# A change to a kernel

A Trainium2 kernel in raw Bass. Each change is traced through the code before it is run; then its result is given, and at the end why.

## The inputs

From the reference program:

~~~python
D_MODEL = 1024
BATCH = 1
SEQ = 512
DEPTH = 2
RET_HEADS = 4
RET_QK_DIM = D_MODEL // RET_HEADS
RET_V_DIM = 2 * RET_QK_DIM
RET_QK_W = RET_HEADS * RET_QK_DIM
RET_V_W = RET_HEADS * RET_V_DIM
RET_CHUNK = 128
ROPE_BASE = 10000.0
SB_HEADS = 16
SB_DIM = 64
SB_W = SB_HEADS * SB_DIM
SB_BLOCK = 128
D_FF = 4 * D_MODEL
N_MOD = 6
EPS = 1e-6
GN_EPS = 1e-5
IN_SPLITS = (RET_QK_W, RET_QK_W, RET_V_W, RET_V_W, SB_W, SB_W, SB_W, D_MODEL, D_MODEL)
IN_W = sum(IN_SPLITS)
kernel_name = "hybrid_retention_stickbreaking_gated_block"
_drawn_inputs = setup_inputs
def setup_inputs(seed: int = 0) -> dict:
    key = jax.random.key(seed)
    ks = jax.random.split(key, 16)
    f32 = jnp.float32
    def w(k, shape, fan_in):
        return jax.random.normal(k, shape, f32) * (fan_in ** -0.5)
    def gain(k, shape):
        return 1.0 + 0.02 * jax.random.normal(k, shape, f32)
    return {
        "x": jax.random.normal(ks[0], (BATCH, SEQ, D_MODEL), f32),
        "c": jax.random.normal(ks[1], (BATCH, D_MODEL), f32),
        "norm_mix_g": gain(ks[2], (DEPTH, D_MODEL)),
        "w_in": w(ks[3], (DEPTH, D_MODEL, IN_W), D_MODEL),
        "w_ret_out": w(ks[4], (DEPTH, RET_V_W, D_MODEL), RET_V_W),
        "w_sb_out": w(ks[5], (DEPTH, SB_W, D_MODEL), SB_W),
        "w_mix_out": w(ks[6], (DEPTH, D_MODEL, D_MODEL), D_MODEL),
        "norm_mlp_g": gain(ks[7], (DEPTH, D_MODEL)),
        "w_up": w(ks[8], (DEPTH, D_MODEL, D_FF), D_MODEL),
        "w_down": w(ks[9], (DEPTH, D_FF, D_MODEL), D_FF),
        "w_ada": w(ks[10], (DEPTH, D_MODEL, N_MOD * D_MODEL), D_MODEL),
        "b_ada": 0.02 * jax.random.normal(ks[11], (DEPTH, N_MOD * D_MODEL), f32),
        "final_g": gain(ks[12], (D_MODEL,)),
    }
def setup_inputs(seed=0):
    import zlib
    import numpy as np
    out = dict(_drawn_inputs(seed))
    spreads = {}
    factors = {'norm_mix_g': 3.283, 'norm_mlp_g': 2.876, 'final_g': 2.878}
    for name, (base, spread) in spreads.items():
        noise = np.random.default_rng([zlib.crc32(name.encode()), seed]).standard_normal(out[name].shape)
        drawn = base * np.exp(spread * noise) if base else spread * noise
        out[name] = __import__('jax').numpy.asarray(drawn.astype(out[name].dtype))
    for name, factor in factors.items():
        out[name] = (out[name] * factor).astype(out[name].dtype)
    return out
~~~

## The kernel

This version passes the check below. Parts that the changes do not touch are left out, as marked.

~~~python
import math
from contextlib import ExitStack
import numpy as np
import concourse.bass as bass
# ... lines 5 to 10 stand in the diff
TB = SEQ // P
UNIT = 256
IN_W = 11264
RET_HEADS, RET_QK, RET_V = 4, 256, 512
SB_HEADS, SB_DIM = 16, 64
SB_GROUPS = SB_HEADS * SB_DIM // UNIT
D_FF = 4096
QUARTERS = D_FF // D
MODS = 6
SHIFT1, SCALE1, GATE1, SHIFT2, SCALE2, GATE2 = range(MODS)
# ... lines 21 to 29 left out
SB_OUT = GB_LAST + 1
MIX = SB_OUT + 4
MLP = MIX + 4
# ... lines 33 to 39 left out
ADA_BATCH = 4
# ... lines 41 to 43 left out
def has_ada(layer, i, batch):
    return layer < DEPTH - 1 or i < RET_LOOPS - 1 or batch == 0
ADA_STEPS = ADA_UNITS + ADA_CREDIT
LO_CREDIT = 4
OFF = [0, 512, 1024, 896]
# ... lines 49 to 55 stand in the diff
        self.eng, self.sem, self.base, self.count = eng, sem, 0, 0
    def mark(self, ins):
        ins.then_inc(self.sem, 1)
        self.count += 1
    def settle(self):
        self.eng.wait_ge(self.sem, self.base + self.count)
    def link(self, ins):
        self.mark(ins)
        self.settle()
def hybrid_trunk(nc, x, c, norm_mix_g, w_in, w_ret_out, w_sb_out, w_mix_out, norm_mlp_g,
# ... lines 66 to 68 left out
    ds = bass.ds
    EXP_LN = "natural_log_exp_and_others"
    ctx = ExitStack()
    with ctx:
        def sb(name, shape, dt=f32):
            return ctx.enter_context(nc.sbuf_tensor(name, shape, dt))
        def sem(name):
            return ctx.enter_context(nc.semaphore(name))
        x_T = sb("x_T", [P, KT, SEQ])
        h_hi = sb("h_hi", [P, KT, SEQ], f32r)
        h_lo = sb("h_lo", [P, KT, SEQ], f32r)
        y_hi = sb("y_hi", [P, KT, SEQ], f32r)
        y_lo = sb("y_lo", [P, KT, SEQ], f32r)
        ya = sb("ya", [P, KT, SEQ])
        w_raw = sb("w_raw", [P, 2, KT, UNIT])
        w_hi = sb("w_hi", [P, 4, KT, P], f32r)
        w_lo = sb("w_lo", [P, 4, KT, P], f32r)
# ... lines 86 to 91 left out
        work = sb("work", [P, WORK])
        v_hi = nc.alloc_sbuf_tensor_at("v_hi", [P, TB, RET_V], f32r, offset=work_base + 4 * V_AT)
        p_lo = nc.alloc_sbuf_tensor_at("p_lo", [P, CAUSAL], f32r, offset=work_base + 4 * P_AT)
        ident = sb("ident", [P, P])
        ones = sb("ones", [P, P])
# ... lines 97 to 99 left out
        mod = sb("mod", [P, (DEPTH * MODS + 2) * KT])
        vecs = sb("vecs", [P, 6, KT])
        c_act = sb("c_act", [P, KT])
        one_c = sb("one_c", [P, 1])
        n_scale = sb("n_scale", [P, 2 * DEPTH * KT])
        n_shift = sb("n_shift", [P, 2 * DEPTH * KT])
        eps_c = sb("eps_c", [P, 1])
        gn_eps_c = sb("gn_eps_c", [P, 1])
        def part(at, *shape):
            n = math.prod(shape)
            assert at + n <= WORK
            v = work[:, at:at + n]
            if len(shape) == 2:
                v = v.rearrange("p (a b) -> p a b", a=shape[0])
            if len(shape) == 3:
                v = v.rearrange("p (a b c) -> p a b c", a=shape[0], b=shape[1])
            return v
# ... lines 117 to 121 left out
        x_tok = ya[:, :, :].rearrange("p a b -> p (a b)").rearrange("p (t d) -> p t d", t=TB)
# ... lines 123 to 127 left out
        rope_t = part(8192, 2, SEQ)
# ... lines 129 to 135 left out
        sb_next = part(0, 3, 1024)
        sb_now = part(3072, 3, 1024)
        terms = part(6144, 2, CAUSAL)
        gate_t = part(8704, SEQ)
        sg = part(0, KT, SEQ)
# ... lines 141 to 147 stand in the diff
        def blocks(buf, i):
            return buf[:, i, :].rearrange("p (s d) -> p s d", s=TB)
# ... lines 150 to 157 stand in the diff
        ADA_BANK = RET_BANKS[2]
        def first_sum(d):
            return ada_sum[:, d % 4, :]
        def scores_of(a):
            return att_flat[:, 3 * a * SEQ:3 * a * SEQ + CAUSAL]
        rows_in, consts_in = sem("rows_in"), sem("consts_in")
        x_in, out_stored = sem("x_in"), sem("out_stored")
        first_in = [sem(f"first_in{s}") for s in range(3)]
        ada_in = [sem("ada_in0"), sem("ada_in1")]
        ada_summed, ada_turned, ada_taken = sem("ada_summed"), sem("ada_turned"), sem("ada_taken")
        first_summed, first_turned = sem("first_summed"), sem("first_turned")
        decay_in, rope_in = sem("decay_in"), sem("rope_in")
        raw_in = [sem("raw_in0"), sem("raw_in1")]
        consts_made, vecs_turned, vecs_ready = sem("consts_made"), sem("vecs_turned"), sem("vecs_ready")
        x_turned, x_ready, x_ready_dve = sem("x_turned"), sem("x_ready"), sem("x_ready_dve")
        c_sig, c_ready, ada_done, mods_ready = sem("c_sig"), sem("c_ready"), sem("ada_done"), sem("mods_ready")
        hi_ready, lo_ready = sem("hi_ready"), sem("lo_ready")
        proj_done = sem("proj_done")
# ... lines 176 to 181 stand in the diff
        moments_ready, ret_rstd_ready, ret_normed = (
            sem("moments_ready"), sem("ret_rstd_ready"), sem("ret_normed"))
        ret_turned, ret_gated, sig_ready = sem("ret_turned"), sem("ret_gated"), sem("sig_ready")
        z_done, log_ready, sp_ready = sem("z_done"), sem("log_ready"), sem("sp_ready")
        broken, weights_exp, weights_ready = sem("broken"), sem("weights_exp"), sem("weights_ready")
        sb_done, sb_half, sb_ready = sem("sb_done"), sem("sb_half"), sem("sb_ready")
        qk_now, v_now = sem("qk_now"), sem("v_now")
        gate_used, merged_sum, merged_half, merged_ready = (
            sem("gate_used"), sem("merged_sum"), sem("merged_half"), sem("merged_ready"))
        u_ready, u_half, u_split = sem("u_ready"), sem("u_half"), sem("u_split")
        y_turned, y_stored, y_stored_dve = (
            sem("y_turned"), sem("y_stored"), sem("y_stored_dve"))
        dve_own, act_own = sem("dve_own"), sem("act_own")
# ... lines 195 to 200 left out
        def _(sp):
            bias_rows = b_ada.rearrange("l (n p) -> (l n) p", p=P)
            sp.dma_start(rows[0:bias_rows.shape[0], :], bias_rows).then_inc(rows_in, 16)
            sp.dma_start(x_tok, x.rearrange("b (t p) d -> p (b t) d", p=P)).then_inc(x_in, 16)
            for n in range(ADA_FIRST):
                if n - 3 in FIRST_ON_PE:
                    sp.wait_ge(ada_done, FIRST_ON_PE.index(n - 3) + 1)
                elif n >= 3:
                    sp.wait_ge(first_summed, FIRST_ON_DVE.index(n - 3) + 1)
# ... lines 210 to 222 left out
            for layer in range(DEPTH):
# ... lines 224 to 251 left out
                def load_quarter(pair, f):
                    for m in range(4):
                        load(pair, MLP + m, wup_v[:, l1, :, ds(f * D + m * UNIT, UNIT)])
                    for m in range(4):
                        load(pair, MLP + 4 + m, wdown_v[:, l1, ds(KT * f, KT), m * UNIT:(m + 1) * UNIT])
                for f in range(QUARTERS - 1):
                    load_quarter(first + 4 * f, f)
                load_quarter(first + 4 * (QUARTERS - 1), QUARTERS - 1)
            for t in range(TB):
                sp.wait_ge(y_stored, t + 1)
                sp.wait_ge(y_stored_dve, t + 1)
                sp.dma_start(out[0, t * P:(t + 1) * P, :], x_tok[:, t, :]).then_inc(out_stored, 16)
            sp.wait_ge(out_stored, 16 * TB)
        @block.gpsimd
        def _(pool):
            pool.memset(ident[:, :], 0.0).then_inc(consts_made, 1)
            pool.memset(ones[:, :], 1.0 / D).then_inc(consts_made, 1)
# ... lines 269 to 282 left out
            pool.sem_inc(lo_ready, LO_CREDIT)
            with pool.Fori(0, UNITS // 2) as v:
                for s in range(4):
                    pool.wait_ge(hi_ready, 4 * v + s + 1)
                    for part_of in range(4):
                        ks = slice(2 * part_of, 2 * part_of + 2)
                        ins = pool.tensor_tensor(w_lo[:, s, ks, :], w_raw[:, s // 2, ks, P * (s % 2):P * (s % 2 + 1)],
                                                 w_hi[:, s, ks, :], ALU.subtract)
                    ins.then_inc(lo_ready, 1)
        @block.scalar
        def _(act):
            own = Chain(act, act_own)
# ... lines 295 to 297 left out
            act.dma_start(decay_t[40:48, 0:P], final_g.rearrange("(n p) -> n p", p=P)).then_inc(consts_in, 16)
            act.wait_ge(vecs_ready, 1)
            act.activation(c_act[:, :], vecs[:, 0, :], ACT.Sigmoid).then_inc(c_sig, 1)
# ... lines 301 to 308 stand in the diff
                    act.activation(x_T[:, k, :], att[:, k % 6, :], ACT.Copy).then_inc(x_ready, 1)
                    act.wait_ge(x_ready, k // 2 + 1)
# ... lines 311 to 351 stand in the diff
                        head = 4 * layer + 2 * i + j
                        u = 6 * j
                        for unit in (u, u + 1):
                            for half in range(2):
                                products(pair, unit, half)
# ... lines 357 to 360 left out
                        for unit in (u + 2, u + 3):
                            for half in range(2):
                                products(pair, unit, half)
                                col = UNIT * (unit - u - 2)
                                act.activation(v_hi[:, 2 * half:2 * half + 2, col:col + UNIT],
                                               proj[:, half, :].rearrange("p (a n) -> p a n", a=2),
                                               ACT.Copy).then_inc(v_half, 1)
                            for half in range(2):
                                split_weights(pair, unit + 2, half)
                        for n, j in enumerate((0, 1, 3, 2)):
                            act.wait_ge(probs_made, 4 * head + n + 1)
                            act.activation(p_hi[:, OFF[j]:OFF[j] + WID[j]], p_ret[:, OFF[j]:OFF[j] + WID[j]],
                                           ACT.Copy).then_inc(probs_half, 1)
# ... lines 374 to 406 left out
                def gate(pair, unit, half, dst, done):
# ... lines 408 to 464 left out
                for half in range(2):
                    gate(first, GB_LAST, half, sg[:, 6 + half, :], bank_free[half])
                for m in range(4):
                    for half in range(2):
# ... lines 469 to 484 stand in the diff
                            k = 2 * m + half
                            products(pair, MLP + m, half)
                            act.activation(relu_t[:, half, :], proj[:, half, :], ACT.Relu).then_inc(bank_free[half], 1)
                            act.wait_ge(u_ready, KT * (4 * layer + f) + k + 1)
# ... lines 489 to 511 stand in the diff
            pe.wait_ge(consts_made, 10)
            pe.wait_ge(rows_in, 16)
            pe.wait_ge(consts_in, 64)
            pe.transpose(att[:, 0, 0:n_rows], rows[0:n_rows, :], ident[0:n_rows, 0:n_rows])
            pe.transpose(att[:, 0, n_rows:n_rows + 6 * KT], decay_t[0:6 * KT, 0:P],
                         ident[0:6 * KT, 0:6 * KT]).then_inc(vecs_turned, 1)
# ... lines 518 to 550 left out
            def half_unit(pair, unit, j, hi, lo, tile_ready=None):
                slot = 2 * (unit % 2) + j
                pe.wait_ge(lo_ready, 4 * pair + 2 * unit + j + 1 + LO_CREDIT)
                pe.wait_ge(bank_free[j], 2 * pair + unit + 1)
                for k in range(KT):
                    if tile_ready:
                        tile_ready(k)
                    for n, (w, a) in enumerate(((w_hi, hi), (w_hi, lo), (w_lo, hi))):
                        last = pe.matmul(proj[:, j, :], w[:, slot, k, :], a[:, k, :],
                                         start=k == 0 and n == 0, stop=k == KT - 1 and n == 2)
                last.then_inc(proj_done, 1)
            def whole_unit(pair, unit, hi, lo, tile_ready=None):
                for j in range(2):
                    half_unit(pair, unit, j, hi, lo, tile_ready if j == 0 else None)
            def first_unit(pair, unit, hi, lo, tile_ready, steps):
                k0 = 0
                for step in steps:
                    for j in range(2):
                        slot = 2 * (unit % 2) + j
                        if k0 == 0:
                            pe.wait_ge(lo_ready, 4 * pair + 2 * unit + j + 1 + LO_CREDIT)
                            pe.wait_ge(bank_free[j], 2 * pair + unit + 1)
                        for k in range(k0, k0 + step):
                            if j == 0:
                                tile_ready(k)
                            for n, (w, a) in enumerate(((w_hi, hi), (w_hi, lo), (w_lo, hi))):
                                last = pe.matmul(proj[:, j, :], w[:, slot, k, :], a[:, k, :],
                                                 start=k == 0 and n == 0, stop=k == KT - 1 and n == 2)
                        if k0 + step == KT:
                            last.then_inc(proj_done, 1)
                    k0 += step
            def token_unit(pair, unit):
                slot = 2 * (unit % 2)
                pe.wait_ge(lo_ready, 4 * pair + 2 * unit + 2 + LO_CREDIT)
                for t in range(TB):
                    if t % 2 == 0:
                        pe.wait_ge(bank_free[t // 2], 2 * pair + unit + 1)
                    for k in range(KT):
                        for n, (w, a) in enumerate(((w_hi, h_hi), (w_lo, h_hi), (w_hi, h_lo))):
                            last = pe.matmul(
                                proj[:, t // 2, UNIT * (t % 2):UNIT * (t % 2 + 1)].rearrange("p (a n) -> p a n", a=2),
                                a[:, k, t * P:(t + 1) * P], w[:, slot:slot + 2, k, :],
# ... lines 593 to 615 stand in the diff
                        token_unit(pair, u + 2)
                        token_unit(pair, u + 3)
                        pe.wait_ge(qk_rotated, 2 * head + 2)
                        for j in range(TB):
# ... lines 620 to 628 left out
                        pe.wait_ge(bank_free[1], 2 * pair + u + 5)
# ... lines 630 to 641 left out
                        pe.wait_ge(ret_normed, 4 * head + TB)
# ... lines 643 to 693 left out
                def group(pair, g, at, last):
# ... lines 695 to 710 left out
                    half_unit(pair, at + 3, 1, h_hi, h_lo)
                    outputs(n + 1, 1)
                for g in range(SB_GROUPS - 1):
# ... lines 714 to 734 stand in the diff
                                      if m == half == 0 else None)
# ... lines 736 to 752 stand in the diff
            own.mark(dve.memset(eps_c[:, :], EPS))
            own.mark(dve.memset(gn_eps_c[:, :], GN_EPS))
            own.mark(dve.memset(mod[:, DEPTH * MODS * KT:(DEPTH * MODS + 2) * KT], 0.0))
            for s in range(2):
                dve.sem_inc(bank_free[s], 1)
# ... lines 758 to 762 left out
            dve.tensor_copy(vecs[:, :, :], att[:, 0, n_rows:n_rows + 6 * KT].rearrange("p (a b) -> p a b", a=6)
                            ).then_inc(vecs_ready, 1)
            dve.wait_ge(vecs_ready, 1)
            dve.wait_ge(c_sig, 1)
# ... lines 767 to 778 stand in the diff
            def weigh_rows(acc, raw, done):
                own.link(dve.tensor_scalar(acc, raw[:, 0, :], c_act[:, 0:1], None, ALU.mult))
                for k in range(1, KT):
                    ins = dve.scalar_tensor_tensor(acc, raw[:, k, :], c_act[:, k:k + 1], acc, ALU.mult, ALU.add)
                    if k < KT - 1:
                        own.link(ins)
                    else:
                        ins.then_inc(done, 1)
# ... lines 787 to 803 left out
            def scale_and_shift(layer, which):
# ... lines 805 to 809 left out
                dve.tensor_copy(n_shift[:, ds(KT * n, KT)], mod[:, ds(shift, KT)]).then_inc(mods_ready, 1)
# ... lines 811 to 813 left out
            def take_ada(layer, i, batch):
# ... lines 815 to 817 left out
                ins = dve.tensor_tensor(mod[:, at], mod[:, at], att[:, ADA_BANK, 0:2 * ADA_BATCH], ALU.add)
                ins.then_inc(ada_taken, 1)
                dve.wait_ge(ada_taken, 6 * layer + 3 * i + batch + 1)
            def products(pair, unit, half):
                dve.wait_ge(proj_done, 4 * pair + 2 * unit + half + 1)
            def taken(pair, unit, half):
# ... lines 824 to 854 stand in the diff
                        head = 4 * layer + 2 * i + h
                        u = 6 * h
                        def low_v(n):
# ... lines 858 to 862 left out
                        dve.wait_ge(rope_in, 16 * layer + 16)
                        for n in range(2):
# ... lines 865 to 872 left out
                            dve.wait_ge(bank_free[1], 2 * pair + u + n + 2)
                            dve.tensor_tensor(b, b, rot, ALU.add).then_inc(qk_rotated, 1)
# ... lines 875 to 881 left out
                        for j in (0, 1, 3, 2):
                            dve.tensor_tensor(p_ret[:, OFF[j]:OFF[j] + WID[j]], att_flat[:, OFF[j]:OFF[j] + WID[j]],
                                              decay_t[:, 0:WID[j]], ALU.mult).then_inc(probs_made, 1)
                        for n, j in enumerate((0, 1, 3, 2)):
                            dve.wait_ge(probs_half, 4 * head + n + 1)
                            ins = dve.tensor_tensor(p_lo[:, OFF[j]:OFF[j] + WID[j]], p_ret[:, OFF[j]:OFF[j] + WID[j]],
# ... lines 888 to 960 left out
                def take_qk(pair, unit):
                    taken(pair, unit, 1)
                    for part_of in (now_k, now_q):
                        ins = dve.tensor_copy(sb_now[:, part_of, :], sb_next[:, part_of, :])
                    ins.then_inc(qk_now, 1)
# ... lines 966 to 974 left out
                def group(pair, g, at, last):
                    n = 8 * layer + 2 * g
                    softplus(n)
                    for half in range(2):
                        taken(pair, at, half)
                        dve.tensor_tensor(ya[:, ds(2 * g + half, 1), :], ya[:, ds(2 * g + half, 1), :],
                                          gate_t.rearrange("p (a n) -> p a n", a=1), ALU.mult).then_inc(gate_used, 1)
# ... lines 982 to 987 left out
                    low_output(n + 1, ds(2 * g + 1, 1))
                    if not last:
                        take_v()
                for g in range(SB_GROUPS - 1):
# ... lines 992 to 998 stand in the diff
                            products(first, SB_OUT + m, half)
                            free(dve.tensor_tensor(merged_t[:, half, :], proj[:, half, :], sg[:, k, :], ALU.mult), half)
                            taken(first, SB_OUT + m, half)
                            dve.tensor_tensor(merged_t[:, half, :], merged_t[:, half, :], ya[:, k, :],
                                              ALU.add).then_inc(merged_sum, 1)
                            dve.wait_ge(merged_half, KT * layer + k + 1)
                            dve.tensor_tensor(h_lo[:, k, :], merged_t[:, half, :], h_hi[:, k, :],
                                              ALU.subtract).then_inc(merged_ready, 1)
# ... lines 1007 to 1019 stand in the diff
                                              ALU.mult).then_inc(u_ready, 1)
# ... lines 1021 to 1042 stand in the diff
    angle = inv_freq[:, None] * np.arange(SEQ, dtype=np.float32)[None, :]
    return np.stack([np.cos(angle), np.sin(angle)], axis=1).astype(np.float32)
def decay_tables():
# ... lines 1046 to 1064 left out
~~~

## The check

Each version is built for the chip and then run in the instruction-level simulator with its race detector on. The run must end, and the outputs must be finite and agree with the reference within bounds. A version can fail by a data race, a semaphore race, a deadlock, NaN or inf, wrong values, a read of memory that it has not written, or a refusal by the build. The simulator fills memory that was never written with NaN and refuses most reads of bytes that still belong to an earlier tile. The race detector takes semaphore waits and drains, with what follows from them, as order. Queue order serves between TensorE's matmuls and transposes, except in the row-tile case below; on another engine it does not order a compute instruction's write after an earlier compute instruction's read, whatever the distance. It also counts as data races, when nothing orders them, two engines on one PSUM bank and 32-partition quadrant, reads included; two matmuls from different row tiles of one tiling mode into one bank and quadrant; and two Pool instructions in which different Q7 cores both read or both write the same 16 partitions, the cores being counted from each operand's start partition. A wait on an engine's compute instruction covers its earlier compute instructions. Most reads of SBUF or PSUM bytes last written under another tensor's name are refused, padding included.

## Change 1, to the kernel above

~~~diff
--- before.py
+++ after.py
@@ -5,6 +5,7 @@
 from concourse import mybir
 P = 128
 D = 1024
+OUT_ORDER = [(t + 2 * pair, half) for pair in range(2) for half in range(2) for t in range(2)]
 SEQ = 512
 DEPTH = 2
 KT = D // P
@@ -49,7 +50,9 @@
 WID = [SEQ - P * j for j in range(TB)]
 CAUSAL = sum(WID)
 V_AT, P_AT = 2048, 6144
-BY_TILE = (1, 1, 1, 1, 1, 3)
+HALF = SEQ // 2
+HALVES = (slice(0, HALF), slice(HALF, SEQ))
+NORM_STEPS = 2 * KT
 BIG = 3.0e38
 class Chain:
     def __init__(self, eng, sem):
@@ -141,7 +144,7 @@
         merged_t = part(4096, 2, SEQ)
         relu_t = part(0, 2, SEQ)
         u_t = part(1024, 2, SEQ)
-        y_T = part(3072, KT, SEQ)
+        y_T = part(2048, KT, SEQ)
         now_k, now_v, now_q = 0, 1, 2
         def tile2(buf, i):
             return buf[:, i, :].rearrange("p (a t) -> p a t", a=2)
@@ -150,8 +153,17 @@
         proj = ctx.enter_context(nc.psum_tensor("proj", [P, 2, SEQ], f32))
         att = ctx.enter_context(nc.psum_tensor("att", [P, 6, SEQ], f32))
         att_flat = att[:, :, :].rearrange("p b n -> p (b n)")
-        at_layer = (part(6144, 2, SEQ), part(7168, SEQ), att[:, 5, :], att[:, 2:4, :])
-        at_mlp = (part(0, 2, SEQ), part(1024, SEQ), att[:, 5, :], att[:, 2:4, :])
+        at_layer = (part(6144, 2, SEQ), part(7168, SEQ))
+        at_mlp = (part(0, 2, SEQ), part(1024, SEQ))
+        TAIL_BANKS = (4, 5)
+        def rstd_of(t):
+            return att[:, t, 0:HALF]
+        def scaled(g):
+            return att[:, 2 + g % 2, 0:HALF]
+        def tail_late(j):
+            return att[:, TAIL_BANKS[j], 0:HALF]
+        def turned_out(t, half):
+            return proj[:, half, :] if t in (0, 3) else att[:, (2, 4)[t - 1] + half, :]
         RET_BANKS = [3, 4, 5, 2]
         TURNED_BANKS = [0, 1, 3, 4]
         SB_OUT_BANK = 5
@@ -176,6 +188,7 @@
         bank_free = [sem("bank_free0"), sem("bank_free1")]
         squared, sq_used, ms_done, rstd_ready = sem("squared"), sem("sq_used"), sem("ms_done"), sem("rstd_ready")
         x_normed, h_half, h_ready = sem("x_normed"), sem("h_half"), sem("h_ready")
+        tail_done, tail_added = sem("tail_done"), sem("tail_added")
         qk_rotated = sem("qk_rotated")
         scores_done, probs_ready, ret_done = sem("scores_done"), sem("probs_ready"), sem("ret_done")
         v_half, probs_made, probs_half = sem("v_half"), sem("probs_made"), sem("probs_half")
@@ -301,8 +314,11 @@
             act.preload_act_table_set(EXP_LN)
             def square(n, k, buffers):
                 if k >= 2:
-                    act.wait_ge(sq_used, 7 * n + max(2, k - 1))
-                act.activation(buffers[0][:, k % 2, :], x_T[:, k, :], ACT.Square).then_inc(squared, 1)
+                    act.wait_ge(sq_used, 8 * n + max(2, k - 1))
+                act.activation(buffers[0][:, k % 2, :], x_T[:, k, :], ACT.Square).then_inc(squared, 1 if k < 6 else 2)
+            def square_half(n, k, t, buffers):
+                act.wait_ge(sq_used, 8 * n + k - 1)
+                act.activation(buffers[0][:, k % 2, HALVES[t]], x_T[:, k, HALVES[t]], ACT.Square).then_inc(squared, 1)
             for k in range(KT):
                 if k % 2:
                     act.wait_ge(x_turned, k + 1)
@@ -311,41 +327,68 @@
                 else:
                     act.wait_ge(x_ready_dve, k // 2 + 1)
                 square(0, k, at_layer)
-            def split_weights(pair, unit, j):
+            def split_weights(pair, unit, j, part_of=None):
                 s = unit % 2
-                act.wait_ge(raw_in[s], 16 * (pair + unit // 2 + 1))
-                act.activation(w_hi[:, 2 * s + j, :, :], w_raw[:, s, :, P * j:P * (j + 1)],
-                               ACT.Copy).then_inc(hi_ready, 1)
+                if part_of != 1:
+                    act.wait_ge(raw_in[s], 16 * (pair + unit // 2 + 1))
+                ks = slice(0, KT) if part_of is None else slice(KT // 2 * part_of, KT // 2 * (part_of + 1))
+                ins = act.activation(w_hi[:, 2 * s + j, ks, :], w_raw[:, s, ks, P * j:P * (j + 1)], ACT.Copy)
+                if part_of != 0:
+                    ins.then_inc(hi_ready, 1)
             def products(pair, unit, j):
                 act.wait_ge(proj_done, 4 * pair + 2 * unit + j + 1)
-            def norm(n, buffers):
-                rstd = buffers[2]
-                act.wait_ge(ms_done, n + 1)
-                own.link(act.activation(rstd, att[:, 0, :], ACT.Ln, bias=eps_c[:, :]))
+            def added(pair, unit, half):
+                act.wait_ge(bank_free[half], 2 * pair + unit + 2)
+            def root(n, t):
+                rstd = rstd_of(t)
+                act.wait_ge(ms_done, 2 * n + t + 1)
+                own.link(act.activation(rstd, rstd, ACT.Ln, bias=eps_c[:, :]))
                 act.activation(rstd, rstd, ACT.Exp, scale=-0.5).then_inc(rstd_ready, 1)
-            def norm_affine(n, buffers, between):
-                norm(n, buffers)
-                act.wait_ge(mods_ready, n + 1)
-                normed = buffers[3]
-                for k in range(KT):
-                    act.wait_ge(x_normed, KT * n + k + 1)
-                    act.activation(h_hi[:, k, :], normed[:, k % 2, :], ACT.Identity,
-                                   bias=n_shift[:, ds(KT * n + k, 1)]).then_inc(h_half, 1)
-                    if k in between:
-                        between[k]()
+            def high_half(n, g):
+                k, t = g % KT, g // KT
+                if g == 0:
+                    act.wait_ge(mods_ready, n + 1)
+                act.wait_ge(x_normed, NORM_STEPS * n + g + 1)
+                act.activation(h_hi[:, k, HALVES[t]], scaled(g), ACT.Identity,
+                               bias=n_shift[:, ds(KT * n + k, 1)]).then_inc(h_half, 1)
+            def tail_first(n, pair, unit, buffers):
+                for j in range(2):
+                    added(pair, unit, j)
+                    square_half(n, 6 + j, 0, buffers)
+                root(n, 0)
+                act.wait_ge(tail_added, 2 * n - 1)
+                square_half(n, 6, 1, buffers)
+            def tail_second(n, buffers):
+                act.wait_ge(tail_added, 2 * n)
+                square_half(n, 7, 1, buffers)
+            def norm_tail(n, pair, unit, buffers):
+                tail_first(n, pair, unit, buffers)
+                for g in range(NORM_STEPS):
+                    high_half(n, g)
+                    if g == 3:
+                        tail_second(n, buffers)
+                    if g == 4:
+                        root(n, 1)
+                    if g in (6, 8):
+                        products(pair, unit, (g - 6) // 2)
+                    if 6 <= g < 10:
+                        split_weights(pair, unit + 2, (g - 6) // 2, g % 2)
             def sigmoid(dst, src):
                 ins = act.activation(dst, src, ACT.Sigmoid)
                 act.preload_act_table_set(EXP_LN)
                 return ins
             for layer in range(DEPTH):
                 first = layer * LAYER_PAIRS
-                act.dma_start(rope_t, rope).then_inc(rope_in, 16)
                 if layer == 0:
+                    act.dma_start(rope_t, rope).then_inc(rope_in, 16)
                     for j in range(2):
                         split_weights(first, 0, j)
-                    norm_affine(0, at_layer, {1: lambda: split_weights(first, 1, 0), 3: lambda: split_weights(first, 1, 1)})
-                else:
-                    norm_affine(2 * layer, at_layer, {1: lambda: split_weights(first, 1, 1)})
+                    for t in range(2):
+                        root(0, t)
+                    for g in range(NORM_STEPS):
+                        high_half(0, g)
+                        if g in (1, 3):
+                            split_weights(first, 1, g // 2)
                 for i in range(RET_LOOPS):
                     pair = first + RET_PAIRS * i
                     for j in range(2):
@@ -469,16 +512,15 @@
                         act.wait_ge(merged_sum, KT * layer + 2 * m + half + 1)
                         act.activation(h_hi[:, 2 * m + half, :], merged_t[:, half, :], ACT.Copy).then_inc(merged_half, 1)
                         split_weights(first, SB_OUT + m + 2, half)
-                def added(pair, unit, half):
-                    act.wait_ge(bank_free[half], 2 * pair + unit + 2)
-                for m in range(4):
+                for m in range(3):
                     for half in range(2):
                         products(first, MIX + m, half)
-                        if (m, half) != (3, 1):
-                            split_weights(first, MIX + m + 2, half)
+                        split_weights(first, MIX + m + 2, half)
                         added(first, MIX + m, half)
                         square(2 * layer + 1, 2 * m + half, at_mlp)
-                norm_affine(2 * layer + 1, at_mlp, {1: lambda: split_weights(first, MIX + 5, 1)})
+                norm_tail(2 * layer + 1, first, MIX + 3, at_mlp)
+                if layer < DEPTH - 1:
+                    act.dma_start(rope_t, rope).then_inc(rope_in, 16)
                 def up(pair, f):
                     for m in range(4):
                         for half in range(2):
@@ -489,23 +531,29 @@
                             act.activation(y_hi[:, k, :], u_t[:, half, :], ACT.Copy).then_inc(u_half, 1)
                             split_weights(pair, MLP + m + 2, half)
                 def down(pair, last):
-                    for m in range(4):
+                    for m in range(3 if last else 4):
                         for half in range(2):
                             products(pair, MLP + 4 + m, half)
-                            if not last or m < 2 or (layer < DEPTH - 1 and (m, half) != (3, 1)):
+                            if not last or m < 2 or layer < DEPTH - 1:
                                 split_weights(pair, MLP + 4 + m + 2, half)
                             if last:
                                 added(pair, MLP + 4 + m, half)
                                 square(2 * layer + 2, 2 * m + half, at_layer)
+                    if last and layer < DEPTH - 1:
+                        norm_tail(2 * layer + 2, pair, MLP + 7, at_layer)
+                    elif last:
+                        tail_first(2 * DEPTH, pair, MLP + 7, at_layer)
+                        tail_second(2 * DEPTH, at_layer)
+                        root(2 * DEPTH, 1)
                 for f in range(QUARTERS - 1):
                     up(first + 4 * f, f)
                     down(first + 4 * f, False)
                 up(first + 4 * (QUARTERS - 1), QUARTERS - 1)
                 down(first + 4 * (QUARTERS - 1), True)
-            norm(2 * DEPTH, at_layer)
-            for t in range(TB):
-                act.wait_ge(y_turned, 2 * t + 2)
-                act.activation(x_tok[:, t, SEQ:2 * SEQ], att[:, 2 * (t % 3) + 1, :], ACT.Copy).then_inc(y_stored, 1)
+            for n, (t, half) in enumerate(OUT_ORDER):
+                if n % 2 == 1:
+                    act.wait_ge(y_turned, n + 1)
+                    act.activation(x_tok[:, t, SEQ * half:SEQ * (half + 1)], turned_out(t, half), ACT.Copy).then_inc(y_stored, 1)
         @block.tensor
         def _(pe):
             n_rows = DEPTH * MODS * KT
@@ -593,23 +641,58 @@
                                 start=k == 0 and n == 0, stop=k == KT - 1 and n == 2)
                     if t % 2:
                         last.then_inc(proj_done, 1)
-            def mean_square(n, buffers):
-                pe.wait_ge(sq_used, 7 * n + 7)
-                pe.matmul(att[:, 0, :], ones[:, :], buffers[1], start=True, stop=False)
-                pe.wait_ge(squared, KT * n + KT)
-                pe.matmul(att[:, 0, :], ones[:, :], buffers[0][:, 1, :], start=False, stop=True).then_inc(ms_done, 1)
-            def normed_ready(n):
-                return lambda k: pe.wait_ge(h_ready, KT * n + k + 1)
+            def mean_square(n, t, buffers):
+                pe.wait_ge(sq_used, 8 * n + 7 + t)
+                pe.matmul(rstd_of(t), ones[:, :], buffers[1][:, HALVES[t]], start=True, stop=False)
+                pe.wait_ge(squared, 10 * n + 8 + 2 * t)
+                pe.matmul(rstd_of(t), ones[:, :], buffers[0][:, 1, HALVES[t]], start=False, stop=True).then_inc(ms_done, 1)
+            def tail_unit(n, pair, unit, hi, lo, buffers):
+                for t in range(2):
+                    for j in range(2):
+                        slot = 2 * (unit % 2) + j
+                        if t == 0:
+                            pe.wait_ge(lo_ready, 4 * pair + 2 * unit + j + 1 + LO_CREDIT)
+                            pe.wait_ge(bank_free[j], 2 * pair + unit + 1)
+                        dst = proj[:, j, HALVES[0]] if t == 0 else tail_late(j)
+                        for k in range(KT):
+                            if (t, j, k) == (1, 0, KT // 2):
+                                mean_square(n, 0, buffers)
+                            for m, (w, a) in enumerate(((w_hi, hi), (w_hi, lo), (w_lo, hi))):
+                                last = pe.matmul(dst, w[:, slot, k, :], a[:, k, HALVES[t]],
+                                                 start=k == 0 and m == 0, stop=k == KT - 1 and m == 2)
+                        last.then_inc(tail_done if t == 0 else proj_done, 1)
+            def normed_unit(n, pair, unit, buffers):
+                for t in range(2):
+                    k0 = 0
+                    for step in (1, 1, 1, 1, 1, 1, 1, 1) if t == 0 else (1, 1, 1, 1, 4):
+                        for j in range(2):
+                            slot = 2 * (unit % 2) + j
+                            if t == k0 == 0:
+                                pe.wait_ge(lo_ready, 4 * pair + 2 * unit + j + 1 + LO_CREDIT)
+                                pe.wait_ge(bank_free[j], 2 * pair + unit + 1)
+                            for k in range(k0, k0 + step):
+                                if j == 0:
+                                    pe.wait_ge(h_ready, NORM_STEPS * n + KT * t + k + 1)
+                                for m, (w, a) in enumerate(((w_hi, h_hi), (w_hi, h_lo), (w_lo, h_hi))):
+                                    last = pe.matmul(proj[:, j, HALVES[t]], w[:, slot, k, :], a[:, k, HALVES[t]],
+                                                     start=k == 0 and m == 0, stop=k == KT - 1 and m == 2)
+                            if t == 1 and k0 + step == KT:
+                                last.then_inc(proj_done, 1)
+                        k0 += step
+                        if n > 0 and t == 0 and k0 == 2:
+                            mean_square(n, 1, buffers)
             for layer in range(DEPTH):
                 first = layer * LAYER_PAIRS
-                mean_square(2 * layer, at_layer)
+                if layer == 0:
+                    for t in range(2):
+                        mean_square(0, t, at_layer)
                 for i in range(RET_LOOPS):
                     pair = first + RET_PAIRS * i
                     for h in range(2):
                         head = 4 * layer + 2 * i + h
                         u = 6 * h
                         if h == i == 0:
-                            first_unit(pair, u, h_hi, h_lo, normed_ready(2 * layer), BY_TILE)
+                            normed_unit(2 * layer, pair, u, at_layer)
                         else:
                             whole_unit(pair, u, h_hi, h_lo)
                         whole_unit(pair, u + 1, h_hi, h_lo)
@@ -714,21 +797,20 @@
                     group(first + 2 * g, g, SB_LOOP, False)
                 group(first, SB_GROUPS - 1, SB_LAST, True)
                 whole_unit(first, GB_LAST, h_hi, h_lo)
-                for m in range(8):
+                for m in range(7):
                     hi, lo, unit = (y_hi, y_lo, SB_OUT + m) if m < 4 else (h_hi, h_lo, SB_OUT + m)
                     tile_ready = {0: lambda k: pe.wait_ge(sb_ready, 8 * layer + k + 2),
                                   4: lambda k: pe.wait_ge(merged_ready, KT * layer + k + 1)}.get(m)
                     for half in range(2):
                         half_unit(first, unit, half, hi, lo, tile_ready if half == 0 else None)
-                mean_square(2 * layer + 1, at_mlp)
+                tail_unit(2 * layer + 1, first, MIX + 3, h_hi, h_lo, at_mlp)
                 def quarter(pair, f):
                     for m in range(4):
-                        if m == 0:
-                            first_unit(pair, MLP, h_hi, h_lo, normed_ready(2 * layer + 1), BY_TILE)
-                        for half in range(2):
-                            if m > 0:
-                                half_unit(pair, MLP + m, half, h_hi, h_lo)
-                    for m in range(4):
+                        if m == f == 0:
+                            normed_unit(2 * layer + 1, pair, MLP, at_mlp)
+                        else:
+                            whole_unit(pair, MLP + m, h_hi, h_lo)
+                    for m in range(4 if f < QUARTERS - 1 else 3):
                         for half in range(2):
                             half_unit(pair, MLP + 4 + m, half, y_hi, y_lo,
                                       (lambda k: pe.wait_ge(u_split, KT * (4 * layer + f) + k + 1))
@@ -736,17 +818,19 @@
                 for f in range(QUARTERS - 1):
                     quarter(first + 4 * f, f)
                 quarter(first + 4 * (QUARTERS - 1), QUARTERS - 1)
-            mean_square(2 * DEPTH, at_layer)
-            for t in range(TB):
-                for half in range(2):
-                    bank = 2 * (t % 3) + half
-                    if t == 3:
-                        pe.wait_ge(y_stored if half else y_stored_dve, 1)
-                    for k in range(4 * half, 4 * half + 4):
-                        pe.wait_ge(x_normed, KT * 2 * DEPTH + k + 1)
-                        last = pe.transpose(att[:, bank, P * (k % 4):P * (k % 4 + 1)], y_T[:, k, P * t:P * (t + 1)],
-                                            ident[:, :])
-                    last.then_inc(y_turned, 1)
+                tail_unit(2 * layer + 2, first + 4 * (QUARTERS - 1), MLP + 7, y_hi, y_lo, at_layer)
+            n = 2 * DEPTH
+            for i, (t, half) in enumerate(OUT_ORDER):
+                if i == 2:
+                    mean_square(n, 1, at_layer)
+                if t == 3:
+                    for e in (y_stored_dve, y_stored):
+                        pe.wait_ge(e, 2)
+                for k in range(4 * half, 4 * half + 4):
+                    pe.wait_ge(x_normed, NORM_STEPS * n + KT * (t // 2) + k + 1)
+                    last = pe.transpose(turned_out(t, half)[:, P * (k % 4):P * (k % 4 + 1)], y_T[:, k, P * t:P * (t + 1)],
+                                        ident[:, :])
+                last.then_inc(y_turned, 1)
         @block.vector
         def _(dve):
             own = Chain(dve, dve_own)
@@ -767,12 +851,17 @@
             dve.tensor_tensor(c_act[:, :], c_act[:, :], vecs[:, 0, :], ALU.mult).then_inc(c_ready, 1)
             def add_square(n, k, buffers):
                 if 1 <= k <= KT - 2:
-                    dve.wait_ge(squared, KT * n + k + 1)
+                    dve.wait_ge(squared, 10 * n + (k + 1 if k < 6 else 8))
                     if k >= 2:
-                        dve.wait_ge(sq_used, 7 * n + k)
+                        dve.wait_ge(sq_used, 8 * n + k)
                     sq, sq_sum = buffers[0], buffers[1]
                     dve.tensor_tensor(sq_sum, sq[:, 0, :] if k == 1 else sq_sum, sq[:, k % 2, :],
-                                      ALU.add).then_inc(sq_used, 2 if k == 1 else 1)
+                                      ALU.add).then_inc(sq_used, 2 if k in (1, 6) else 1)
+            def add_last_square(n, t, buffers):
+                dve.wait_ge(squared, 10 * n + 7 + 2 * t)
+                dve.wait_ge(sq_used, 8 * n + 6 + t)
+                sq_sum = buffers[1][:, HALVES[t]]
+                dve.tensor_tensor(sq_sum, sq_sum, buffers[0][:, 0, HALVES[t]], ALU.add).then_inc(sq_used, 1)
             def copy_x(k):
                 dve.wait_ge(x_turned, k + 1)
                 dve.tensor_copy(x_T[:, k, :], att[:, k % 6, :]).then_inc(x_ready_dve, 1)
@@ -824,31 +913,65 @@
                 dve.wait_ge(bank_free[half], 2 * pair + unit + 2)
             def free(ins, half):
                 ins.then_inc(bank_free[half], 1)
-            def norm(n, buffers):
-                dst = buffers[3]
-                dve.wait_ge(mods_ready, n + 1)
-                dve.wait_ge(rstd_ready, n + 1)
-                for k in range(KT + 1):
-                    if k < KT:
-                        if k >= 2:
-                            dve.wait_ge(h_ready, KT * n + k - 1)
-                        dve.scalar_tensor_tensor(dst[:, k % 2, :], x_T[:, k, :], n_scale[:, ds(KT * n + k, 1)],
-                                                 buffers[2], ALU.mult, ALU.mult).then_inc(x_normed, 1)
-                    if k >= 1:
-                        dve.wait_ge(h_half, KT * n + k)
-                        dve.scalar_tensor_tensor(h_lo[:, k - 1, :], dst[:, (k - 1) % 2, :],
-                                                 n_shift[:, ds(KT * n + k - 1, 1)], h_hi[:, k - 1, :],
-                                                 ALU.add, ALU.subtract).then_inc(h_ready, 1)
             def add_to_x(pair, unit, half, k, gate_col):
                 products(pair, unit, half)
                 free(dve.scalar_tensor_tensor(x_T[:, k, :], proj[:, half, :], mod[:, ds(gate_col + k, 1)],
                                               x_T[:, k, :], ALU.mult, ALU.add), half)
+            def add_tail(n, j, t, pair, unit, gate_col):
+                gate, x = mod[:, ds(gate_col + 6 + j, 1)], x_T[:, 6 + j, HALVES[t]]
+                if t == 0:
+                    dve.wait_ge(tail_done, 2 * n - 1 + j)
+                    free(dve.scalar_tensor_tensor(x, proj[:, j, HALVES[0]], gate, x, ALU.mult, ALU.add), j)
+                else:
+                    products(pair, unit, j)
+                    dve.scalar_tensor_tensor(x, tail_late(j), gate, x, ALU.mult, ALU.add).then_inc(tail_added, 1)
+            def scale_step(n, g):
+                k, t = g % KT, g // KT
+                if k == 0:
+                    dve.wait_ge(rstd_ready, 2 * n + t + 1)
+                if g >= 2:
+                    dve.wait_ge(h_ready, NORM_STEPS * n + g - 1)
+                dve.scalar_tensor_tensor(scaled(g), x_T[:, k, HALVES[t]], n_scale[:, ds(KT * n + k, 1)],
+                                         rstd_of(t), ALU.mult, ALU.mult).then_inc(x_normed, 1)
+            def low_step(n, g):
+                k, t = g % KT, g // KT
+                dve.wait_ge(h_half, NORM_STEPS * n + g + 1)
+                dve.scalar_tensor_tensor(h_lo[:, k, HALVES[t]], scaled(g), n_shift[:, ds(KT * n + k, 1)],
+                                         h_hi[:, k, HALVES[t]], ALU.add, ALU.subtract).then_inc(h_ready, 1)
+            def norm(n, between):
+                dve.wait_ge(mods_ready, n + 1)
+                for g in range(NORM_STEPS + 1):
+                    if g < NORM_STEPS:
+                        scale_step(n, g)
+                    if g in between:
+                        between[g]()
+                    if g >= 1:
+                        low_step(n, g - 1)
+            def norm_tail(n, pair, unit, gate_col, buffers, last=False):
+                add_square(n, 5, buffers)
+                add_tail(n, 0, 0, pair, unit, gate_col)
+                add_last_square(n, 0, buffers)
+                add_tail(n, 1, 0, pair, unit, gate_col)
+                between = {0: lambda: add_tail(n, 0, 1, pair, unit, gate_col),
+                           2: lambda: add_last_square(n, 1, buffers),
+                           3: lambda: add_tail(n, 1, 1, pair, unit, gate_col)}
+                if not last:
+                    norm(n, between)
+                else:
+                    for g in range(NORM_STEPS):
+                        k, t = g % KT, g // KT
+                        if k == 0:
+                            dve.wait_ge(rstd_ready, 2 * n + t + 1)
+                        dve.scalar_tensor_tensor(y_T[:, k, HALVES[t]], x_T[:, k, HALVES[t]], vecs[:, 5, k:k + 1],
+                                                 rstd_of(t), ALU.mult, ALU.mult).then_inc(x_normed, 1)
+                        if g in between:
+                            between[g]()
             for layer in range(DEPTH):
                 first = layer * LAYER_PAIRS
                 dve.sem_inc(ada_summed, ADA_CREDIT)
                 if layer == 0:
                     scale_and_shift(0, 0)
-                norm(2 * layer, at_layer)
+                    norm(0, {})
                 for i in range(RET_LOOPS):
                     pair = first + RET_PAIRS * i
                     for h in range(2):
@@ -992,7 +1115,7 @@
                     group(first + 2 * g, g, SB_LOOP, False)
                 group(first, SB_GROUPS - 1, SB_LAST, True)
                 gates = MODS * KT * layer
-                for m in range(8):
+                for m in range(7):
                     for half in range(2):
                         k = 2 * (m % 4) + half
                         if m < 4:
@@ -1007,13 +1130,13 @@
                         else:
                             add_square(2 * layer + 1, k - 1, at_mlp)
                             add_to_x(first, SB_OUT + m, half, k, gates + KT * GATE1)
-                norm(2 * layer + 1, at_mlp)
+                norm_tail(2 * layer + 1, first, MIX + 3, gates + KT * GATE1, at_mlp)
                 def quarter(pair, f, last):
                     for m in range(4):
                         for half in range(2):
                             k = 2 * m + half
                             n = KT * (4 * layer + f) + k
-                            if last:
+                            if last and layer < DEPTH - 1:
                                 dve.memset(ya[:, k, :], 0.0)
                             taken(pair, MLP + m, half)
                             dve.tensor_tensor(u_t[:, half, :], relu_t[:, half, :], relu_t[:, half, :],
@@ -1021,22 +1144,21 @@
                             dve.wait_ge(u_half, n + 1)
                             dve.tensor_tensor(y_lo[:, k, :], u_t[:, half, :], y_hi[:, k, :],
                                               ALU.subtract).then_inc(u_split, 1)
-                    for m in range(4):
+                    for m in range(3 if last else 4):
                         for half in range(2):
                             k = 2 * m + half
                             if last:
                                 add_square(2 * layer + 2, k - 1, at_layer)
                             add_to_x(pair, MLP + 4 + m, half, k, gates + KT * GATE2)
+                    if last:
+                        norm_tail(2 * layer + 2, pair, MLP + 7, gates + KT * GATE2, at_layer, layer == DEPTH - 1)
                 for f in range(QUARTERS - 1):
                     quarter(first + 4 * f, f, False)
                 quarter(first + 4 * (QUARTERS - 1), QUARTERS - 1, True)
-            dve.wait_ge(rstd_ready, 2 * DEPTH + 1)
-            for k in range(KT):
-                dve.scalar_tensor_tensor(y_T[:, k, :], x_T[:, k, :], vecs[:, 5, k:k + 1], at_layer[2],
-                                         ALU.mult, ALU.mult).then_inc(x_normed, 1)
-            for t in range(TB):
-                dve.wait_ge(y_turned, 2 * t + 1)
-                dve.tensor_copy(x_tok[:, t, 0:SEQ], att[:, 2 * (t % 3), :]).then_inc(y_stored_dve, 1)
+            for n, (t, half) in enumerate(OUT_ORDER):
+                if n % 2 == 0:
+                    dve.wait_ge(y_turned, n + 1)
+                    dve.tensor_copy(x_tok[:, t, SEQ * half:SEQ * (half + 1)], turned_out(t, half)).then_inc(y_stored_dve, 1)
 def rope_tables():
     half = RET_QK // 2
     inv_freq = np.power(np.float32(10000.0), -np.arange(half, dtype=np.float32) / np.float32(half))
~~~

### Trace

1. The hunks, in order.
- `OUT_ORDER` is added; `BY_TILE` gives way to `HALF`, `HALVES` and `NORM_STEPS` = 16.
- `y_T` moves from work 3072 to 2048. `at_layer`/`at_mlp` lose their PSUM members. `rstd_of` (att banks 0, 1), `scaled` (2, 3), `tail_late` (4, 5) and `turned_out` (proj, att 2..5) are new.
- Semaphores `tail_done` and `tail_added` are new.
- ACT: `square` counts, `square_half`, `root`, `high_half`, `norm_tail`, a partial `split_weights`, a moved rope load, and a new output loop.
- PE: `mean_square` per half, `tail_unit`, `normed_unit`, seven units instead of eight, transposes in `OUT_ORDER`.
- DVE: `add_square` counts, `add_tail`, `scale_step`, `low_step`, `norm_tail`, `ya` memset only for layer 0, and a new output loop.
- The SP block has no hunk.

2. Do the square counts agree? Norm 0: `squared` gets 1 for k=0..5 and 2 for k=6, 7, total 10. `sq_used` gets 2 (k=1), 1 for k=2..5, 2 (k=6), total 8. In a tail, four `square_half` make 7, 8, 9, 10, and two `add_last_square` make 7 and 8. `mean_square` waits 8n+7 and 10n+8, then 8n+8 and 10n+10. For n=1 these are 15/18 and 16/20, each reached exactly. Buffer reuse: `square_half` k=6 waits 8n+5 (reader k=4 done), k=7 waits 8n+6 (reader k=5 done). The counts fit.

3. Can the tail deadlock (n=1)?
- PE finishes t=0 for j=0, 1 (`tail_done` 1, 2), then half of t=1 j=0, then `mean_square(n, 0)`.
- DVE runs `add_square` 5, `add_tail(0,0)` on `tail_done` 1, and `add_last_square(n, 0)`, which wants `squared` 17. ACT supplies it after `added(pair, unit, 0)`, freed by that first add.
- DVE then adds j=1, ACT squares k=7, PE gets 15 and 18, and `root(n, 0)` runs.
- DVE scale 0, then `add_tail(0,1)` on PE's proj_done; `tail_added` 1 lets ACT square (6, t1) and proceed to `high_half(0)`.
- At g=2 DVE takes `squared` 19; at g=3 it adds j=1, so `tail_added` is 2. ACT's `tail_second` after g=3 needs just that.
- `root(n, 1)` after g=4 wants `ms_done` 4, from `normed_unit` at k0=2, which needs `h_ready` 2 past the base and the squares above.
No cycle appears in these lines.

4. Do the norm's PSUM accesses collide? `scale_step(g)` writes bank 2+g%2 after `h_ready` g-1, so low step g-2 has finished with it. ACT's `high_half(g)` reads after `x_normed` g+1, and DVE's `low_step(g)` after `h_half` g+1. While ACT reads bank 3 for g=1, DVE touches bank 2. DVE reads `rstd_of(0)` in bank 0 while PE writes bank 1. Each DVE instruction has only one PSUM tensor input (x_T with rstd, scaled with h_hi, x with proj), which satisfies the Trainium skill's PSUM page.

5. Do the accumulation groups clear one another? That page says a first matmul clears the written bits of the whole bank over the quadrants it writes. In `normed_unit` the t=1 group starts only after t=0 has run k=0..7 in that bank, and j=0 and 1 are separate banks. In `tail_unit` the late halves go to att 4 and 5, while the mean square goes to att 0. No open group loses its bits.

6. Is `bank_free` still counted once per unit? In a tail `add_tail(..., 0)` frees each bank once and the late add increments `tail_added` instead, so `normed_unit`'s wait of 2·pair+unit+1 is met. Weight slots: the tail's `products` wait on `proj_done` is past both token halves before `split_weights(pair, unit + 2, ...)` overwrites them. MIX+4 is split at m=2, MIX+5 at g=6..9. The pool's counts are unaffected.

7. Is the final norm's memory sound? `y_T` covers work 2048..6144, above `u_t` (1024..2048) and up to the square buffers at 6144. `rope_t` at 8192 does not meet it. The moved rope load follows ACT's waits on later DVE work, so the `gate_t` readers precede it.

8. PE output banks. `OUT_ORDER` runs pair, half, t: (0,0), (1,0), (0,1), (1,1), (2,0), (3,0), (2,1), (3,1). t=1 uses att 2, 3; t=2 uses att 4, 5, last read by `add_tail` at g=3 while the transpose waits for `x_normed` past g=8. t=3 reuses proj after `pe.wait_ge(e, 2)` on both engines. Proj was emptied by DVE positions 0 and 2, which is `y_stored_dve` 2. That reuse is covered.

9. Who fills `x_tok`, and in which counts? DVE takes `n % 2 == 0`: (0,0), (0,1), (2,0), (2,1), so `y_stored_dve` 1..4. ACT takes the odd positions: (1,0), (1,1), (3,0), (3,1), so `y_stored` 1..4. Formerly DVE stored half 0 and ACT half 1 of every t, so count t+1 on both meant block t was complete. Now a single engine stores both halves of a block.

10. Does the store loop still wait for whole blocks? It is unchanged: `sp.wait_ge(y_stored, t + 1)`, `sp.wait_ge(y_stored_dve, t + 1)`, then the DMA from `x_tok[:, t, :]`, all 1024 columns.
- t=0: waits 1 and 1. Done are (0,0) by DVE and (1,0) by ACT. The DMA also reads columns 512..1023 of block 0, written by DVE's second copy, (0,1), at `y_stored_dve` 2.
- t=1: waits 2 and 2; both halves are in.
- t=2: waits 3 and 3; (2,0) is in, (2,1) comes at 4, so it is uncovered.
- t=3: waits 4 and 4; complete.

11. Could another edge order the (0,1) copy against the first store? That copy waits `y_turned` 3, which PE raises after `mean_square(n, 1)` and four transposes. Of the `y_turned` counts `y_stored` 1 follows only 2, and `y_stored_dve` 1 is the first copy itself. SP waits on nothing further before issuing, and the copy waits on nothing of SP's. The DMA's read of x_tok[:, 0, 512:1024] and DVE's write are therefore unordered on every schedule. The bytes were written earlier under `ya`, of which `x_tok` is a view, so an unwritten-memory refusal is not the expected symptom.

12. Weighing: no cycle or illegal operand was found in the printed lines, and the hidden lines 210 to 251 and others could not be traced. The certain fault is the first output store against DVE's (0,1) copy, repeated at t=2. Stale values in the output might also follow, but the race detector should report the missing order. The forecast is a data race on `x_tok` at the output stores.

Verdict before the run: it fails with a data race (chance of passing: 4 in 100).

### Result

The version failed with a data race.

~~~text
RaceCondition: Single-core race (core 0)
READ(work) without proper synchronization with prior op WRITE(work) which is Activation instruction #17, but this READ is only synchronized with Activation instructions through #15.
Prior Instruction I-625 : ACT Activation out=[dt.float32@work_set+6656:[[9216, 128], [1, 512]]] in=[dt.float32@x_T_set+3584:[[4096, 128], [1, 512]], 0, 1, 0] func=ActivationFunctionType.Square  update:S[squared]+=2
Current Instruction I-2981 :  PE Matmult wait:S[squared]>=8 out=[dt.float32@att_set:[[3072, 128], [1, 256]]] in=[dt.float32@work_set+6656:[[9216, 128], [1, 256]], dt.float32@ones_set:[[128, 128], [1, 128]]] start_tensor_calc=False stop_tensor_calc=True tile_size=(128, 128) tile_position=(0, 0)  update:S[ms_done]++1
~~~

## Trying a fix

The message sets PE's read of work+6656, the second square slot, at `squared` >= 8 against ACT's Square of `x_T` k=7, instruction #17; the wait covers ACT only through #15. Step 2 recounted only n=1. For n=0, `square` gives 1 for each k=0..5, 2 for k=6 (total 8), 2 for k=7 (total 10). So `mean_square(0, 0, ...)`, waiting 10n+8, passes before k=7 is written; only in tails does 8 mean k=7's first half. The changed count and wait set this off. For n=0 both halves need 10. Mending the wait leaves `add_square`'s 8 for k=6 right. The other printed square counts recount correctly. A separate count fault, steps 9 to 11, remains: blocks 0 and 2 end at `y_stored_dve` 2 and 4, blocks 1 and 3 at `y_stored` 2 and 4.

~~~diff
--- before.py
+++ after.py
@@ -272,6 +272,6 @@
                 load_quarter(first + 4 * (QUARTERS - 1), QUARTERS - 1)
             for t in range(TB):
-                sp.wait_ge(y_stored, t + 1)
-                sp.wait_ge(y_stored_dve, t + 1)
+                sp.wait_ge(y_stored, 2 * (t // 2) + 2)
+                sp.wait_ge(y_stored_dve, 2 * (t // 2) + 2)
                 sp.dma_start(out[0, t * P:(t + 1) * P, :], x_tok[:, t, :]).then_inc(out_stored, 16)
             sp.wait_ge(out_stored, 16 * TB)
@@ -645,5 +645,5 @@
                 pe.wait_ge(sq_used, 8 * n + 7 + t)
                 pe.matmul(rstd_of(t), ones[:, :], buffers[1][:, HALVES[t]], start=True, stop=False)
-                pe.wait_ge(squared, 10 * n + 8 + 2 * t)
+                pe.wait_ge(squared, 10 * n + (8 + 2 * t if n > 0 else 10))
                 pe.matmul(rstd_of(t), ones[:, :], buffers[0][:, 1, HALVES[t]], start=False, stop=True).then_inc(ms_done, 1)
             def tail_unit(n, pair, unit, hi, lo, buffers):
~~~

At n=0 PE now waits for all ten counts, so k=7 is complete for either half; `squared` reaches 10 without PE's help, so no cycle arises. Tail waits stay as they were. The stores wait for 2, 2, 4, 4 on both semaphores, and both end at 4, so every block is whole and the loop ends. The remaining risk is a third fault hidden so far, in omitted SP waits or in PSUM bank reuse, since the run stopped at the first norm. Chance of passing: 77 in 100.

The patched version passed the check.

The pass confirms the two hunks together. Neither was tested alone, so no run shows that the store race was real, and the patched version was not run on a chip. The sentence before the run that `squared` reaches 10 "without PE's help" is too strong: ACT's squares of norm 0 need `x_T`, which comes from PE's transposes through `x_turned`. A cycle is avoided only if PE issues these before its `mean_square` calls; they stand in left-out lines. The wait for 10 is exact for norm 0. The store waits order more than needed: one engine fills each block, yet SP waits on both, so block 0's store also waits for ACT's (1,1) copy. Waiting only on the engine that fills the block would do.

## Why change 1 failed

The deciding rule is the check's: a wait on an engine's compute instructions orders those whose increments its count needs, with the same engine's earlier compute instructions and what these in turn waited for, but no later write. The Trainium skill's architecture overview agrees that engines synchronise only through semaphores. The kernel before the change was protected by one increment per k and a wait of `KT * n + KT`. A chip could be harmed: PE may sum slot 1's older k=5 squares into the first half's mean square (not run).

The trace in hindsight. The outcome was reached by a wrong cause: the deciding steps were 9 to 11, on the output stores.

Step 2 is false in "The counts fit.": it tests the waits only for n=1.

Step 12 is false in ranking the "first output store" as the fault to come: the run stopped at norm 0.

The store fault stands on the printed lines, at t=0 and t=2, though no run shows it. The patched version lacks it, waiting `2 * (t // 2) + 2` on both engines' semaphores. Step 7 names only the `gate_t` readers: `rope_t` also overlaps `terms` at work 8192..8704, whose uses are in left-out lines, so the printed lines do not settle the order of that load.

To carry over. When one semaphore counts differently sized pieces on two paths that share a wait formula, list which write brings the count to each waited value on each path, the first call with n=0 included; matching totals do not show that the waits between them are right.
